# A change to a kernel

A Trainium2 kernel in raw Bass. Each change is traced through the code before it is run; then its result is given, and at the end why.

## The inputs

From the reference program:

~~~python
D_MODEL = 1024
BATCH = 1
SEQ = 512
DEPTH = 2
NORM_EPS = 1e-6
D_FF = 2816
D_MIX = D_MODEL
MLA_HEADS = 8
MLA_NOPE_DIM = 64
MLA_ROPE_DIM = 32
MLA_V_DIM = 64
MLA_QK_DIM = MLA_NOPE_DIM + MLA_ROPE_DIM
MLA_Q_RANK = 256
MLA_KV_RANK = 128
MLA_WIDTH = MLA_HEADS * MLA_V_DIM
ROPE_THETA = 10000.0
Q_BLOCK = 128
CONV_WIDTH = D_MIX // 4
CONV_KERNEL = 31
HY_WIDTH = D_MIX - MLA_WIDTH - CONV_WIDTH
HY_ORDER = 2
HY_SHORT_KERNEL = 3
HY_EMB_DIM = 33
HY_FILTER_DIM = 64
HY_FAST_DECAY_PCT = 0.3
HY_SLOW_DECAY_PCT = 1.5
HY_DECAY_TARGET = 1e-2
HY_FILTER_OUT = HY_ORDER * 2 * HY_WIDTH
IN_MLA_Q = MLA_Q_RANK
IN_MLA_KV = MLA_KV_RANK
IN_MLA_KPE = MLA_ROPE_DIM
IN_CONV = 2 * CONV_WIDTH
IN_HY = (HY_ORDER + 1) * HY_WIDTH
OFF_Q = 0
OFF_KV = OFF_Q + IN_MLA_Q
OFF_KPE = OFF_KV + IN_MLA_KV
OFF_CONV = OFF_KPE + IN_MLA_KPE
OFF_HY = OFF_CONV + IN_CONV
IN_COLS = OFF_HY + IN_HY
DEPTH_2 = 1
MEM_LEN = 256
HEAD_DIM = 64
NSA_HEADS = 16
NSA_KV_GROUPS = 4
CMP_LEN = 32
CMP_STRIDE = 16
def setup_inputs(seed=0):
    out = dict(first_inputs(seed))
    for name, value in second_inputs(seed + 1).items():
        if name != "x":
            out[name + "_2"] = value
    return out
def setup_inputs(seed=0):
    import zlib
    import numpy as np
    out = dict(_drawn_inputs(seed))
    spreads = {}
    factors = {'conv_ln_b': 2.895,
     'hy_filt_freq': 5.54,
     'g_mix_2': 3.128,
     'cmp_pos_k_2': 64.0,
     'cmp_pos_v_2': 64.0,
     'b_rg_a_2': 33.855,
     'b_rg_i_2': 8.0,
     'g_mem_2': 8.0,
     'g_mlp_2': 10.204,
     'g_final_2': 8.065,
     'conv_b_2': 3.632}
    for name, (base, spread) in spreads.items():
        noise = np.random.default_rng([zlib.crc32(name.encode()), seed]).standard_normal(out[name].shape)
        drawn = base * np.exp(spread * noise) if base else spread * noise
        out[name] = __import__('jax').numpy.asarray(drawn.astype(out[name].dtype))
    for name, factor in factors.items():
        out[name] = (out[name] * factor).astype(out[name].dtype)
    return out
~~~

## The kernel

This version passes the check below. Parts that the changes do not touch are left out, as marked.

~~~python
import itertools
import math
from contextlib import ExitStack
import numpy as np
import concourse.bass as bass
from concourse import mybir
F32 = mybir.dt.float32
F32R = mybir.dt.float32r
I32 = mybir.dt.int32
ALU = mybir.AluOpType
ACT = mybir.ActivationFunctionType
AX = mybir.AxisListType
P = 128
T = 512
TB = T // P
# ... lines 16 to 21 left out
HEADS, NOPE, ROPE, VDIM = 8, 64, 32, 64
QK = NOPE + ROPE
QRANK, KVRANK = 256, 128
TAPS = 31
CONVC = 256
HYC = 256
# ... lines 28 to 31 left out
HD = 64
NCMP = (T - 32) // 16 + 1
# ... lines 34 to 42 left out
RING = 4
# ... lines 44 to 58 left out
    for layer in range(DEPTH):
# ... lines 60 to 73 left out
        for part in parts:
# ... lines 75 to 100 left out
    before = FIRST[s - 1] if s else 0
# ... lines 102 to 121 left out
def build(nc, d):
# ... lines 123 to 125 left out
    with ctx:
        base0 = (nc.sbuf_base + 31) // 32 * 32
        def place(name, shape, dt, at):
            return nc.alloc_sbuf_tensor_at(name, shape, dt, offset=base0 + at)
        K1 = 1024
        KB2 = T * 4
        X_AT, U_AT, RING_AT = 0, 16 * K1, 48 * K1
        H_AT = 96 * K1
        TMP_AT = 144 * K1
        ROPE_AT = 166 * K1
        SMALL_AT = 170 * K1
        x = place("x", [P, KC, T], F32, X_AT)
        u_hi = place("u_hi", [P, KC, T], F32R, U_AT)
        u_lo = place("u_lo", [P, KC, T], F32R, U_AT + 16 * K1)
        w_raw = [place(f"w_raw{i}", [P, SLOT], F32, RING_AT + i * SLOT * 4) for i in range(RING)]
        w_hi = [place(f"w_hi{i}", [P, SLOT], F32R, RING_AT + (4 + i) * SLOT * 4) for i in range(SPLIT)]
        w_lo = [place(f"w_lo{i}", [P, SLOT], F32R, RING_AT + (6 + i) * SLOT * 4) for i in range(SPLIT)]
        h_hi = place("h_hi", [P, 12, T], F32R, H_AT)
        h_lo = place("h_lo", [P, 12, T], F32R, H_AT + 24 * K1)
        sq = [place(f"sq{i}", [P, T], F32, TMP_AT + i * KB2) for i in range(2)]
        std = place("std", [P, T], F32, TMP_AT + 2 * KB2)
        rinv = place("rinv", [P, T], F32, TMP_AT + 3 * KB2)
# ... lines 148 to 153 stand in the diff
        at = SMALL_AT + (ncols * 4 + 31) // 32 * 32
        ident = place("ident", [P, P], F32, at)
        ones = place("ones", [P, P], F32, at + 512)
        rot = place("rot", [P, P], F32, at + 1024)
        mx, nb, sums, e0, ri = (place(name, [P, 8, 8], F32, at + 1536 + 256 * k)
                                for k, name in enumerate(("mx", "nb", "sums", "e0", "ri")))
        weighed, inverse = mx[:, 0, :], nb[:, 0, :]
        mxc, sumc, ric, floors = (place(name, [P, 8], F32, at + 1536 + 5 * 256 + 32 * k)
                                  for k, name in enumerate(("mxc", "sumc", "ric", "floors")))
        assert at + 1536 + 5 * 256 + 4 * 32 <= 175 * K1
        R_AT = 175 * K1
        def mid(name, shape, at, dt=F32):
            return place(name, shape, dt, at)
# ... lines 167 to 170 left out
        tails = place("tails", [P, 8, SLOT], F32, RING_AT)[:, :, KC * P:SLOT]
        hy, y_conv = tails[:, 0:6, :], tails[:, 6:8, :]
# ... lines 173 to 179 left out
        f_sum = mid("f_sum", [P, 2, 2, HYC], R_AT + 8 * K1)
        f_front = mid("f_front", [P, 2, HYC], R_AT + 12 * K1)
# ... lines 182 to 184 left out
        fsum = mid("fsum", [P, TB, 2, HYC], R_AT + 16 * K1)
        fdif = mid("fdif", [P, TB, 2, HYC], R_AT + 24 * K1)
        dft = mid("dft", [P, 2, 2, 2, T // 2], R_AT)
        spec = mid("spec", [P, 2, 2, 2, 2, HYC], R_AT + 16 * K1)
        odds = [mid(f"odds{i}", [P, T], H_AT + 12 * K1 + 512 + 2 * i * K1) for i in range(2)]
        idft = mid("idft", [P, 2, 2, T], U_AT + 8 * K1)
        idft0 = [mid(f"idft0{j}", [P, 2, T], TMP_AT + (4 + 5 * j) * KB2) for j in range(2)]
# ... lines 192 to 250 left out
        psum = ctx.enter_context(nc.psum_tensor("psum", [P, 8 * T], F32))
        banks = [psum[:, T * i:T * i + T] for i in range(8)]
# ... lines 253 to 262 left out
        def sem(name):
            return ctx.enter_context(nc.semaphore(name))
# ... lines 265 to 270 left out
        sq_ready = sem("sq_ready")
        sq_used = sem("sq_used")
        sum_done = sem("sum_done")
        rinv_ready = sem("rinv_ready")
        gate_ready = sem("gate_ready")
        hid_full = sem("hid_full")
        u_full = sem("u_full")
# ... lines 278 to 282 left out
        vec_ready = sem("vec_ready")
        act_ready = sem("act_ready")
# ... lines 285 to 307 left out
        c_less = sem("c_less")
        c_exp = sem("c_exp")
        c_norm = sem("c_norm")
        c_turned = sem("c_turned")
        c_taken = sem("c_taken")
        o_taken = sem("o_taken")
        consts_in = sem("consts_in")
# ... lines 315 to 320 stand in the diff
        f_prod = sem("f_prod")
        turn_done = sem("turn_done")
        turn_taken = sem("turn_taken")
        fwd_done = sem("fwd_done")
        odd_taken = sem("odd_taken")
        even_taken = sem("even_taken")
        first_tables_in = sem("first_tables_in")
# ... lines 328 to 344 left out
        def col(name, layer, k, rows=P):
            c = places[(name, layer) if layer is not None else name] + k
            return cols[0:rows, c:c + 1]
# ... lines 348 to 401 left out
        def _(sp):
            sp.dma_start(x[:, :, :], d["xt"]).then_inc(consts_in, 16)
            sp.dma_start(cols[:, :], d["cols"]).then_inc(consts_in, 16)
            sp.dma_start(ident[:, :], d["ident"]).then_inc(consts_in, 16)
            n = 0
            for k, first, count in plan:
                src = d[f"w{k}"]
                def load(j, i=None):
# ... lines 410 to 412 left out
                    index = first + j if i is None else i * RING + (first + j)
# ... lines 414 to 430 left out
        def _(pool):
            n = 0
            for k, first, count in plan:
                def split(j, i=None):
# ... lines 435 to 448 left out
                    for q in range(PIECES):
                        part = slice(q * size, q * size + size)
                        ins = pool.tensor_tensor(lo[:, part], raw[:, part], hi[:, part].bitcast(F32), ALU.subtract)
                    ins.then_inc(w_split, 1)
# ... lines 453 to 463 left out
        def _(pe):
# ... lines 465 to 485 left out
            def norm(tiles, size=T, split=True, m=None):
                m = w.bank() if m is None else m
                out = open_bank(m)
                for c in range(tiles):
                    pe.wait_ge(sq_ready, w.sq + 1)
                    pe.matmul(out[:, 0:size], ones[:, :], sq[w.sq % 2][:, 0:size], start=(c == 0),
                              stop=(c == tiles - 1)).then_inc(sq_used, 1)
# ... lines 493 to 497 left out
            def norm_x(split=True):
# ... lines 499 to 501 left out
                pe.wait_ge(sq_used, w.sq)
                pe.matmul(out[:, :], ones[:, :], std[:, :], start=True, stop=True).then_inc(sum_done, 1)
# ... lines 504 to 536 left out
            def filter_products(layer, at):
                if 1 <= at < 4:
# ... lines 539 to 545 left out
                    pe.matmul(banks[4 + l % 2][0:HYF, :], lhs, rhs, start=True, stop=True).then_inc(f_prod, 1)
# ... lines 547 to 614 left out
            def pairs(units):
# ... lines 616 to 626 left out
                for s in range(steps + 2):
# ... lines 628 to 634 left out
                    if now and now[0][0]["i"] == 0:
# ... lines 636 to 638 left out
                        for t in range(TB):
                            pe.matmul(score_c[:, 2 * CPAD * t:2 * CPAD * t + 2 * CPAD], q2[:, hp, P * t:P * t + P],
                                      k_cmp[:, g, :, :].rearrange("p e n -> p (e n)"), start=True, stop=True,
                                      skip_group_check=True)
# ... lines 643 to 651 left out
                    def project(gap, gaps):
                        nonlocal at
                        end = FIRST[s] + CHUNKS[s] * (gap + 1) // gaps if s < steps else at
                        for g in range(at, end):
# ... lines 656 to 662 left out
                            pe.matmul(bank[:, :], hi[:, c, :], u_hi[:, c, :], start=(c == 0), stop=False,
                                      skip_group_check=True)
                            pe.matmul(bank[:, :], hi[:, c, :], u_lo[:, c, :], start=False, stop=False,
                                      skip_group_check=True)
                            mm = pe.matmul(bank[:, :], lo[:, c, :], u_hi[:, c, :], start=False, stop=(c == KC - 1),
                                           skip_group_check=True)
# ... lines 669 to 711 left out
                    if last:
                        if first:
                            pe.wait_ge(o_taken, w.item)
                            g = last[0][0]["head"] // (HEADS2 // GROUPS)
                            pe.matmul(pair_out[:, :], v_cmp[:, g, :, :].rearrange("p e c -> p (e c)"),
                                      pt_c[:, :, :].rearrange("p c q -> p (c q)"), start=True, stop=False,
                                      skip_group_check=True)
                        pe.wait_ge(g_taken, turns)
                        for b in range(2):
                            for c in range(groups):
                                end = b == 1 and c == groups - 1
                                for e, (u, k) in enumerate(last):
                                    mm = pe.matmul(pair_out[u["rows"], P * u["i"]:P * u["i"] + P], u["v"][b][c],
                                                   pt2[:, (2 * e + b) * groups + c, :], start=False, stop=end,
                                                   skip_group_check=True)
# ... lines 727 to 741 left out
            def mixer(layer):
# ... lines 743 to 753 left out
                v0 = w.vec
# ... lines 755 to 758 left out
                def turn(o):
# ... lines 760 to 763 left out
                    else:
                        pe.wait_ge(vec_ready, v0 + 4)
# ... lines 766 to 809 left out
                for j in range(2):
                    pe.wait_ge(vec_ready, v0 + j + 1)
# ... lines 812 to 817 left out
                pe.wait_ge(u_full, f0 + 2)
                for g, (a, m) in enumerate(at["rope q"]):
# ... lines 820 to 826 left out
                pe.matmul(banks[7][0:QK, :], rot[0:QK, 0:QK], hm_q[0:QK, 3, :], start=True,
# ... lines 828 to 830 left out
                pe.wait_ge(u_full, f0 + 3)
                for t, (a, m) in enumerate(at["v"]):
# ... lines 833 to 844 left out
                for g, m in enumerate(at["turned q"]):
                    out = open_bank(m)
                    wait_taken(pe, at["rope q"][g][1])
                    pe.matmul(out[:, :], rot[:, :], htmp[g][:, :], start=True, stop=True).then_inc(rope_turned, 1)
                def sums_of_squares(out, tiles=2, first=True, last=True):
                    for c in range(tiles):
                        pe.wait_ge(sq_ready, w.sq + 1)
                        pe.matmul(out[:, :], ones[:, :], sq[w.sq % 2][:, :], start=(first and c == 0),
                                  stop=(last and c == tiles - 1), skip_group_check=True).then_inc(sq_used, 1)
# ... lines 854 to 859 stand in the diff
                        if s == 2:
                            pe.wait_ge(tables_in, 16 * (layer + 1))
                        mm = back(1, c, j, banks[3 + 2 * c])
                        if j == 1:
                            mm.then_inc(back_done, 1)
                    elif s == 7:
# ... lines 866 to 886 stand in the diff
                pe.wait_ge(even_taken, 4 * layer + 4)
                pe.wait_ge(vec_ready, v0 + 7)
                attention(mla_units(), beside_slot)
                w.full += 8
                w.act += 8
                w.vec += 15
                w.split += 8
                late = (6, 7, 4, 5, 0, 1, 2, 3)
                halves = {}
                def half(j, begin, end):
                    n = w.n + j
                    if begin == 0:
                        pe.wait_ge(w_split, n + 1)
                        halves[j] = open_bank(w.m + j)
                    hi, lo = weights(n, KC)
                    for i in range(begin, end):
                        if j == 0:
                            u_arrives(i)
                        c, out = late[i], halves[j][:, :]
                        pe.matmul(out, hi[:, c, :], u_hi[:, c, :], start=(i == 0), stop=False, skip_group_check=True)
                        pe.matmul(out, hi[:, c, :], u_lo[:, c, :], start=False, stop=False, skip_group_check=True)
                        mm = pe.matmul(out, lo[:, c, :], u_hi[:, c, :], start=False, stop=(i == KC - 1),
                                       skip_group_check=True)
# ... lines 910 to 913 left out
                sums_of_squares(banks[5], 1, first=False)
# ... lines 915 to 929 left out
            pe.wait_ge(vec_ready, 1)
            w.vec += 1
            w.loads += 2
            for layer in range(DEPTH):
                norm_x()
                ffn(PARTS, 2, STEPS1, layer)
                if layer == 0:
                    w.vec += 2
# ... lines 938 to 972 left out
            for k in range(2):
# ... lines 974 to 977 left out
                for tc in range(2):
                    for c in range(KC):
                        for q, (a_, b_) in enumerate(((mem_hi, hi), (mem_lo, hi), (mem_hi, lo))):
                            mm = pe.matmul(out[:, P * tc:P * tc + P], a_[:, c, P * tc:P * tc + P], b_[:, c, :],
                                           start=(c == 0 and q == 0), stop=(c == KC - 1 and q == 2),
                                           skip_group_check=True)
                mm.then_inc(gemm_done, 1)
            kx_ready = w.m - 1
            def cross(k):
                if k < 8:
                    hp, i = divmod(k, TB)
                    if k == 0:
                        for m in range(kx_ready - 5, kx_ready + 1):
                            wait_taken(pe, m)
                        pe.wait_ge(vec_ready, w.vec)
                    else:
                        pe.wait_ge(x_exp, 2 * k)
                    for e in range(2):
                        r = slice(HD * e, HD * e + HD)
                        pe.matmul(score_x[e][:, 0:MEM], qx[r, hp, P * i:P * i + P], kx[r, hp, :], start=True, stop=True,
                                  skip_group_check=True).then_inc(x_full, 1)
                if 3 <= k < 11:
# ... lines 1000 to 1004 left out
                    for c in range(2):
                        for e in range(2):
                            h = 2 * hp + e
                            mm = pe.matmul(out_x[HD * e:HD * e + HD, P * i:P * i + P], vx[:, c, HD * h:HD * h + HD],
                                           ptx[j % 2][:, 2 * e + c, :], start=(c == 0), stop=(c == 1),
                                           skip_group_check=True)
# ... lines 1011 to 1020 left out
            for side in range(2):
# ... lines 1022 to 1034 left out
                pe.wait_ge(vec_ready, w.vec)
# ... lines 1036 to 1104 left out
        def _(act):
# ... lines 1106 to 1113 left out
            def to_high(dst):
                act.wait_ge(u_full, w.full + 1)
                act.activation(dst, full[w.split % 3][:, 0:dst.shape[-1]], ACT.Copy).then_inc(u_hi_ready, 1)
                w.full += 1
                w.split += 1
            def norm(srcs, dim, ready, highs=None, size=T, between=None, m=None):
                for c, s in enumerate(srcs):
                    ready(c)
                    if w.sq >= 2:
                        act.wait_ge(sq_used, w.sq - 1)
                    act.activation(sq[w.sq % 2][:, 0:size], s, ACT.Square).then_inc(sq_ready, 1)
# ... lines 1125 to 1128 left out
                act.wait_ge(sq_used, w.sq)
                if w.norm:
                    act.wait_ge(rinv_ready, w.norm)
# ... lines 1132 to 1170 left out
            def ffn(parts, per, steps=None, layer=0):
                at = 0
                for p, part in enumerate(parts):
                    first = 0
                    def chunk(i, c):
# ... lines 1176 to 1187 left out
                        act.activation(dst, htmp[c % 2][:, :], ACT.Copy).then_inc(h_hi_ready, 1)
# ... lines 1189 to 1219 left out
            def filter_sines(layer, at):
                if at == 0 and layer == 0:
# ... lines 1222 to 1224 left out
                    for k, (table, angle) in enumerate(((sinq, f_a), (cosq, f_n))):
                        act.wait_ge(vec_ready, w.vec + k + 1)
                        for r in range(0, P, 32):
                            ins = act.activation(table[r:r + 32, :], angle[NOPE:QK, :], ACT.Sin)
                        ins.then_inc(act_ready, 1)
# ... lines 1230 to 1246 left out
            def take_spectrum(layer, part):
                for j in range(2):
# ... lines 1249 to 1251 left out
                    act.activation(odds[j][:, :], banks[4 + 2 * j][:, :], ACT.Copy).then_inc(spec_odd, 1)
            def attention(units, beside_slot):
                u0, p0 = w.unit, w.part
                for s in range(len(units) + TURN):
                    if s >= TURN:
# ... lines 1257 to 1260 left out
                        for b in range(len(u["v"])):
                            act.wait_ge(t_full, p + b + 1)
                            nch, rows = len(u["chunks"]), u["chunks"][0][1]
                            act.activation(u["pt"][k % 4][0:rows, b, 0:nch, :],
                                           turned[(p + b) % 2][0:rows, 0:P * nch]
                                           .rearrange("p (c q) -> p c q", q=P), ACT.Copy).then_inc(t_taken, 1)
                    if s < len(units):
# ... lines 1268 to 1273 left out
                        act.activation(keep[:, 0:n], sc[:, 0, 0:n], ACT.Exp, bias=nb[:, j, 0:1],
                                       scale=u["scale"], accum_out=sums[:, j, 0:1]).then_inc(exp_done, 1)
# ... lines 1276 to 1279 left out
            def pairs(units):
# ... lines 1281 to 1284 left out
                for s in range(steps + 2):
# ... lines 1286 to 1311 left out
                    if groups == 1:
                        act.wait_ge(c_turned, units[2 * s - 2]["head"] // 2 + 1)
                        act.activation(pt_c[:, :, :], pair_turned[0:2 * CPAD, :].rearrange("p (c q) -> p c q", q=P),
                                       ACT.Copy).then_inc(c_taken, 1)
                    for e in range(2):
                        for g in range((groups + 1) // 2 * e, (groups + 1) // 2 if e == 0 else groups):
                            act.wait_ge(g_turned, turns + 1)
                            act.activation(pt2[:, 4 * g:4 * g + 4, :],
                                           pair_turned[:, :].rearrange("p (c q) -> p c q", q=P),
                                           ACT.Copy).then_inc(g_taken, 1)
                            turns += 1
                        if e == 0 and s < steps and units[2 * s]["i"] == 0:
                            act.wait_ge(c_less, units[2 * s]["head"] // 2 + 1)
                            act.activation(prob_c[:, :], prob_c[:, :], ACT.Exp, scale=HD ** -0.5).then_inc(c_exp, 1)
                        if s < steps:
# ... lines 1327 to 1333 left out
                            for b in range(2):
                                act.activation(keep[b][:, 0:n_], sc[:, b, 0:n_], ACT.Exp, bias=nb[:, j, b:b + 1],
                                               scale=u["scale"], accum_out=sums[:, j, b:b + 1])\
# ... lines 1337 to 1343 left out
            def mixer(layer):
# ... lines 1345 to 1349 left out
                v0 = w.vec
# ... lines 1351 to 1360 left out
                def square(src):
                    if w.sq >= 2:
                        act.wait_ge(sq_used, w.sq - 1)
                    act.activation(sq[w.sq % 2][:, :], src, ACT.Square).then_inc(sq_ready, 1)
# ... lines 1365 to 1377 left out
                def take_turned(o):
                    for b in range(2):
                        act.wait_ge(turn_done, 4 * layer + 2 * o + b + 1)
                        act.activation(HYENA[o][1][:, 2 * b:2 * b + 2, :].rearrange("p t c -> p (t c)"), banks[4 + b][:, :],
                                       ACT.Copy).then_inc(turn_taken, 1)
                def take_odd(o, j):
# ... lines 1384 to 1388 left out
                    act.activation(HYENA[o][0][j][:, :], banks[4 + 2 * j][:, :], ACT.Copy).then_inc(odd_taken, 1)
# ... lines 1390 to 1396 left out
                for name, dim, used in (("norm q", QRANK, 1), ("norm kv", KVRANK, 0)):
                    act.wait_ge(sq_used, w.sq - used)
                    act.wait_ge(rinv_ready, w.norm)
                    m = at[name]
                    take(std[:, :], ring[m % 4][:, :], m, ACT.Sqrt, scale=1.0 / dim, bias=col("eps", None, 0))
                    w.norm += 1
                w.full += 3
                for g, (a, m) in enumerate(at["rope q"]):
# ... lines 1405 to 1409 left out
                for t, (a, m) in enumerate(at["v"]):
                    small_done(a)
                    take(v_all[:, t, :], ring[m % 4][:, :], m)
                for hp in range(0, HEADS, 2):
                    for dst, (a, m) in zip((k_all, q_all), at["plain"][hp:hp + 2]):
                        small_done(a)
                        act.activation(dst[0:NOPE, hp, :], ring[m % 4][0:NOPE, :], ACT.Copy)
                        take(dst[0:NOPE, hp + 1, :], ring[m % 4][NOPE:P, :], m)
                def deviation(src, used, dim):
                    act.wait_ge(sq_used, used)
# ... lines 1420 to 1425 stand in the diff
                i0, sq0 = w.item, w.sq
                def squared_tile(t):
                    act.wait_ge(o_taken, i0 + t + 1)
                    square(y_mla[:, t, :])
                def beside_slot(s):
                    if s < 6:
                        h = s + 2
                        act.wait_ge(rope_put, 3 * layer + 3)
                        act.activation(q_all[NOPE:QK, h, :], htmp[h // 4][ROPE * (h % 4):ROPE * (h % 4) + ROPE, :],
                                       ACT.Copy).then_inc(act_ready, 1)
                    elif s in (8, 10):
# ... lines 1437 to 1451 stand in the diff
                        act.wait_ge(vec_ready, v0 + 14 + s - 27)
                        act.activation(y_conv[:, s - 27, :], y_conv[:, s - 27, :], ACT.Silu,
                                       bias=col("ln_b", layer, s - 27)).then_inc(act_ready, 1)
                    elif s == 29:
                        for t in range(2):
                            act.wait_ge(act_ready, w.act + 7 + t)
                            square(y_conv[:, t, :])
# ... lines 1459 to 1469 stand in the diff
                w.act += 8
                w.split += 4
                for c in range(4):
                    to_high(u_hi[:, c, :])
                w.n += 8
                w.m += 8
# ... lines 1476 to 1480 left out
            w.vec += 1
# ... lines 1482 to 1490 left out
            u0 = w.full
            norm([x[:, c, :] for c in range(KC)], D, lambda c: act.wait_ge(u_full, u0 - KC + c + 1), high_tiles())
# ... lines 1493 to 1497 left out
            act.activation(lamt[:, 1, :], lamt[:, 0, :], ACT.Exp, scale=-1.0).then_inc(act_ready, 1)
            w.act += 2
            w.vec += 1
            v0 = w.vec
            for t in range(KC):
# ... lines 1503 to 1505 left out
                if t >= 2:
                    act.wait_ge(vec_ready, v0 + t - 1)
# ... lines 1508 to 1510 left out
                if t >= 1:
                    act.wait_ge(vec_ready, v0 + t)
# ... lines 1513 to 1520 left out
                act.activation(th[:, :], rs[:, :], ACT.Tanh, scale=lamt[:, 7, t:t + 1]).then_inc(act_ready, 1)
                act.wait_ge(act_ready, w.act + 1)
                act.activation(sqt[:, :], th[:, :], ACT.Sqrt).then_inc(act_ready, 1)
# ... lines 1524 to 1538 left out
                elif t == 6:
                    act.wait_ge(mem_scaled, 1)
                    act.activation(mem_hi[:, :, :], mem_t[:, :, :], ACT.Copy).then_inc(mem_high, 1)
            w.vec += KC
            act.wait_ge(vec_ready, w.vec)
# ... lines 1544 to 1558 left out
            def cross(k):
                if 2 <= k < 10:
# ... lines 1561 to 1564 left out
                    act.activation(ptx[j % 2][:, :, :], turned_x[:, :].rearrange("p (c q) -> p c q", q=P),
                                   ACT.Copy).then_inc(x_taken, 1)
                if k < 8:
                    for e in range(2):
# ... lines 1569 to 1572 left out
                        act.activation(prob_x[x_ % 6][:, :], score_x[e][:, 0:MEM], ACT.Exp, bias=nb[:, x_ % 8, 0:1],
                                       scale=HD ** -0.5, accum_out=sums[:, x_ % 8, 0:1]).then_inc(x_exp, 1)
            for side in range(2):
                if side == 1:
                    act.wait_ge(vec_ready, w.vec)
                for k in range(2):
# ... lines 1579 to 1581 left out
                    for half in range(2):
                        rows = slice(HD * half, HD * half + HD)
                        act.activation(c_dup[0:HD, 2 * k + half, :], src[rows, :], ACT.Copy)
                        ins = act.activation(c_dup[HD:P, 2 * k + half, 0:T - 1], src[rows, 1:T], ACT.Copy)
                    ins.then_inc(taken[m % 4], 1)
# ... lines 1587 to 1647 left out
            for c in range(KC):
                act.activation(u_hi[:, c, :], y2[:, c, :], ACT.Copy).then_inc(u_hi_ready, 1)
# ... lines 1650 to 1656 left out
        def _(dve):
            w = Walk()
            links = [0]
            def step(ins):
                links[0] += 1
                ins.then_inc(dve_link, 1)
                return links[0]
            def link(ins):
                dve.wait_ge(dve_link, step(ins))
# ... lines 1666 to 1669 left out
            def arrived(ins):
                w.vec += 1
                return ins.then_inc(vec_ready, 1)
            def norm(srcs, gains, outs=None, lows=None, highs=None, size=T, signal=None, gathered=False, m=None,
# ... lines 1674 to 1679 left out
                else:
                    dve.wait_ge(root_in, root)
                if w.full:
                    dve.wait_ge(u_full, w.full)
                if w.hid:
                    dve.wait_ge(hid_full, w.hid)
                dve.reciprocal(rinv[:, 0:size], std[:, 0:size]).then_inc(rinv_ready, 1)
                w.norm += 1
                dve.wait_ge(rinv_ready, w.norm)
                count = len(srcs)
                for c in range(count + 1):
                    if c < count:
# ... lines 1692 to 1697 left out
                        dve.scalar_tensor_tensor(out, srcs[c], gains(c), rinv[:, 0:size], ALU.mult,
                                                 ALU.mult).then_inc(signal or u_full, 1)
# ... lines 1700 to 1711 left out
            def pass_over_x(scale, gains=None, over_operands=False):
                def scaled(c):
                    if w.split + c >= 3:
                        dve.wait_ge(u_ready, w.split + c - 2)
                    if w.hid:
                        dve.wait_ge(hid_full, w.hid)
                    dve.tensor_scalar(full[(w.split + c) % 3][:, :], x[:, c, :], gains(c), None,
                                      ALU.mult).then_inc(u_full, 1)
# ... lines 1720 to 1923 left out
                        dve.tensor_scalar(nb[:, j, 0:1], mx[:, j, 0:1], -u["scale"], None, ALU.mult)\
# ... lines 1925 to 1942 left out
            def pairs(units, take_tile):
# ... lines 1944 to 1949 left out
                for s in range(steps + 2):
# ... lines 1951 to 1975 left out
                        dve.scalar_tensor_tensor(nb[:, j, 0:2], mx[:, j, 0:2], -u["scale"],
                                                 floors[:, 2 * u["i"]:2 * u["i"] + 2], ALU.mult, ALU.min)\
# ... lines 1978 to 1982 left out
                    for b in extras:
# ... lines 1984 to 1987 left out
                        if kind == "q":
# ... lines 1989 to 1991 left out
                            dve.tensor_tensor(q2[:, t, :], out, sq[0][:, :], ALU.add).then_inc(taken[m % 4], 1)
# ... lines 1993 to 2024 left out
            def mixer(layer):
                def c(name, k, rows=P):
                    return col(name, layer, k, rows)
# ... lines 2028 to 2032 left out
                dve.reciprocal(inverse[:, 0:4], ring[m_sum % 4][:, 0:4]).then_inc(taken[m_sum % 4], 1)
                at = mixer_banks(w)
                v0 = w.vec
# ... lines 2036 to 2039 left out
                def convolve(count):
                    for t, tap in itertools.islice(taps, count):
                        src, acc = conv_pad[:, t, tap:tap + T], y_conv[:, t, :]
                        dve.wait_ge(dve_link, last[t])
                        if tap == 0:
                            ins = dve.tensor_scalar(acc, src, c("conv_w", TAPS * t), c("conv_b", t), ALU.mult, ALU.add)
                        else:
                            ins = dve.scalar_tensor_tensor(acc, src, c("conv_w", TAPS * t + tap), acc,
# ... lines 2048 to 2059 left out
                def shorten(k):
# ... lines 2061 to 2067 left out
                    dve.scalar_tensor_tensor(hy[:, h, 0:T - 1], src[:, 1:T], c("short_w", 3 * h + 2),
                                             hy[:, h, 0:T - 1], ALU.mult, ALU.add).then_inc(taken[m % 4], 1)
                def through(o, j):
# ... lines 2071 to 2075 left out
                    dve.wait_ge(vec_ready, w.vec)
# ... lines 2077 to 2088 left out
                def gated(o, ch):
                    dve.wait_ge(vec_ready, w.vec)
# ... lines 2091 to 2100 left out
                    ins = dve.scalar_tensor_tensor(tmp, parity(hy[:, k, :]), weighed[:, k:k + 1],
                                                   src[:, :].rearrange("p (r q) -> p r q", r=2), ALU.mult, ALU.add)
                    if o == 0:
                        ins.then_inc(taken[m % 4], 1)
# ... lines 2105 to 2109 left out
                def rope(i, raw, cos, sin, turned_, mark=None):
# ... lines 2111 to 2115 left out
                    ins = dve.tensor_tensor(t2, turned_, sin, ALU.mult)
                    if mark is None:
                        ins.then_inc(rope_taken, 1)
                        dve.wait_ge(rope_taken, layer + 1)
                    else:
                        ins.then_inc(taken[mark % 4], 1)
# ... lines 2122 to 2152 left out
                norm([hm_q[:, t, :] for t in range(2)], lambda t: c("g_q", t), outs=[qn[:, t, :] for t in range(2)],
                     m=at["norm q"])
                norm([hm_q[:, 2, :]], lambda t: c("g_kv", 0), outs=[kvn[:, 0, :]], m=at["norm kv"])
# ... lines 2156 to 2158 left out
                rope(0, hm_q[0:QK, 3, :], cosq[0:QK, :], sinq[0:QK, :], banks[7][0:QK, :])
# ... lines 2160 to 2162 left out
                through(1, 0)
                through(1, 1)
                for g in range(2):
                    m = at["turned q"][g]
                    rope(1 + g, htmp[g][:, :], cosq[:, :], sinq[:, :], ring[m % 4][:, :], m)
                dve.wait_ge(rope_put, 3 * layer + 2)
                for h in range(2):
# ... lines 2170 to 2186 stand in the diff
                                      ALU.subtract).then_inc(u_ready, 1)
                    w.split += 1
                def beside_slot(s):
                    if s < 5:
                        convolve(2)
                    elif s in (6, 8):
# ... lines 2193 to 2223 stand in the diff
                w.full += 2
                for t in range(2):
                    low(4 + t, y_conv[:, t, :])
                norm([y_mla[:, k, :] for k in range(4)], lambda k: c("g_out", k),
                     lows=[u_lo[:, k, :] for k in range(4)], highs=[u_hi[:, k, :] for k in range(4)],
                     root=4 * layer + 4)
                pass_over_x(1.0, lambda k: col("g_ffn2", layer, k), over_operands=True)
            arrived(dve.memset(ones[:, :], 1.0))
            dve.wait_ge(consts_in, 16 * 3)
            w.loads += 2
            pass_over_x(None, lambda k: col("g_ffn1", 0, k))
            for layer in range(DEPTH):
                ffn(PARTS, 2, None, STEPS1, layer)
                mixer(layer)
                ffn(PARTS, 2, (lambda k: col("g_ffn1", layer + 1, k)) if layer < DEPTH - 1 else None)
            norm(x_tiles(), lambda c: col("g_final1", None, c), outs=x_tiles(), gathered=True)
# ... lines 2240 to 2246 left out
            link(dve.reciprocal(t_, t_))
# ... lines 2248 to 2257 left out
            w.vec += 1
            dve.sem_inc(vec_ready, 1)
            n0, m0, v0 = w.n, w.m, w.vec
# ... lines 2261 to 2274 left out
            for t in range(KC):
# ... lines 2276 to 2297 left out
                if t in (4, 5):
                    for c in range(4 * (t - 4), 4 * (t - 4) + 4):
                        ins = dve.scalar_tensor_tensor(mem_t[:, c, :], mem_t[:, c, :], col("g_mem", None, c),
                                                       rinv[:, 0:MEM], ALU.mult, ALU.mult)
                    if t == 5:
                        ins.then_inc(mem_scaled, 1)
# ... lines 2304 to 2338 left out
            def shifted(side, half):
                for i in range(8 * half, 8 * half + 8):
                    ins = dve.tensor_scalar(c_blk[:, i, :, :], c_dup[:, :, 2 * i:2 * i + 16 * (NCMP - 1) + 1:16],
# ... lines 2342 to 2456 left out
        for part in PARTS:
# ... lines 2458 to 2485 left out
    for part in PARTS2:
# ... lines 2487 to 2546 left out
~~~

## The check

Each version is built for the chip and then run in the instruction-level simulator with its race detector on. The run must end, and the outputs must be finite and agree with the reference within bounds. A version can fail by a data race, a semaphore race, a deadlock, NaN or inf, wrong values, a read of memory that it has not written, or a refusal by the build. The simulator fills memory that was never written with NaN and refuses most reads of bytes that still belong to an earlier tile.

## Change 1, to the kernel above

~~~diff
--- before.py
+++ after.py
@@ -148,6 +148,8 @@
         full = [place(f"full{i}", [P, T], F32, TMP_AT + (4 + i) * KB2) for i in range(3)]
         sg = [place(f"sg{i}", [P, T], F32, TMP_AT + (7 + i) * KB2) for i in range(2)]
         htmp = [place(f"htmp{i}", [P, T], F32, TMP_AT + (9 + i) * KB2) for i in range(2)]
+        diag = place("diag", [P, TB, P], F32, TMP_AT + 2 * KB2)
+        root4, inv4 = (place(name, [P, TB], F32, TMP_AT + 3 * KB2 + 64 * e) for e, name in enumerate(("root4", "inv4")))
         cosq = place("cosq", [P, T], F32, ROPE_AT)
         sinq = place("sinq", [P, T], F32, ROPE_AT + KB2)
         cols = place("cols", [P, ncols], F32, SMALL_AT)
@@ -315,6 +317,9 @@
         small_in = sem("small_in")
         tables_in = sem("tables_in")
         mean_done = sem("mean_done")
+        inverse_in = sem("inverse_in")
+        diag_in = sem("diag_in")
+        spread_done = sem("spread_done")
         root_in = sem("root_in")
         f_in = sem("f_in")
         decay_in = [sem(f"decay_in{i}") for i in range(2)]
@@ -854,6 +859,18 @@
                         w.sq += 1
                     if last:
                         w.norm += 1
+                def sums_as_columns(out):
+                    for c in range(2):
+                        pe.wait_ge(sq_ready, w.sq + 1)
+                        for t in range(TB):
+                            mm = pe.matmul(out[:, t:t + 1], sq[w.sq % 2][:, P * t:P * t + P], ones[:, 0:1],
+                                           start=(c == 0 and t == 0), stop=(c == 1), skip_group_check=True)
+                        mm.then_inc(sq_used, 1)
+                        w.sq += 1
+                def spread(i, out):
+                    pe.wait_ge(diag_in, 3 * layer + i)
+                    pe.matmul(out[:, :], ones[:, :], diag[:, :, :].rearrange("p t n -> p (t n)"), start=True, stop=True,
+                              skip_group_check=True).then_inc(spread_done, 1)
                 def beside_slot(s):
                     if s in (2, 3, 4, 5):
                         c, j = divmod(s - 2, 2)
@@ -866,21 +883,23 @@
                         pe.wait_ge(act_ready, w.act + 6)
                     elif s == 12:
                         pe.wait_ge(vec_ready, v0 + 8)
-                        sums_of_squares(banks[3])
+                        sums_as_columns(banks[3])
                     elif s == 15:
                         pe.wait_ge(vec_ready, v0 + 11)
                         for t in range(2):
                             mm = pe.matmul(banks[5][:, :], ones[:, :], y_conv[:, t, :], start=(t == 0), stop=(t == 1))
                         mm.then_inc(mean_done, 1)
                     elif s == 20:
-                        pe.wait_ge(root_in, 4 * layer + 1)
-                        sums_of_squares(banks[3])
+                        pe.wait_ge(u_full, w.full + 2)
+                        sums_as_columns(banks[3])
                     elif s == 26:
                         pe.wait_ge(vec_ready, v0 + 13)
                         sums_of_squares(banks[5], last=False)
                     elif s == 31:
-                        pe.wait_ge(root_in, 4 * layer + 2)
-                        sums_of_squares(banks[3])
+                        pe.wait_ge(vec_ready, v0 + 15)
+                        sums_as_columns(banks[3])
+                    elif s in (17, 24, 35):
+                        spread((17, 24, 35).index(s) + 1, banks[3])
                     elif s == 33:
                         sums_of_squares(banks[5], 1, first=False, last=False)
                 pe.wait_ge(odd_taken, 4 * layer + 4)
@@ -1420,6 +1439,19 @@
                     act.wait_ge(rinv_ready, w.norm)
                     act.activation(std[:, :], src, ACT.Sqrt, scale=1.0 / dim, bias=col("eps", None, 0)).then_inc(root_in, 1)
                     w.norm += 1
+                def columns_root(src, used, dim):
+                    act.wait_ge(sq_used, used)
+                    act.wait_ge(inverse_in, roots[0])
+                    act.activation(root4[:, :], src[:, 0:TB], ACT.Sqrt, scale=1.0 / dim, bias=col("eps", None, 0))\
+                        .then_inc(root_in, 1)
+                def diagonals():
+                    roots[0] += 1
+                    act.wait_ge(inverse_in, roots[0])
+                    act.wait_ge(spread_done, roots[0] - 1)
+                    for t in range(TB):
+                        ins = act.activation(diag[:, t, :], ident[:, :], ACT.Copy, scale=inv4[:, t:t + 1])
+                    ins.then_inc(diag_in, 1)
+                roots = [3 * layer]
                 def high(c, src, full_at):
                     act.wait_ge(u_full, full_at)
                     act.activation(u_hi[:, c, :], src, ACT.Copy).then_inc(u_hi_ready, 1)
@@ -1437,15 +1469,20 @@
                         act.wait_ge(vec_ready, v0 + 8 + (s - 8) // 2)
                         square(hy[:, 4 + (s - 8) // 2, :])
                     elif s == 13:
-                        deviation(banks[3][:, :], sq0 + 2, HYC)
+                        act.wait_ge(rinv_ready, w.norm)
+                        columns_root(banks[3], sq0 + 2, HYC)
+                    elif s in (15, 34):
+                        diagonals()
                     elif s in (17, 18):
                         act.wait_ge(vec_ready, v0 + 12 + s - 17)
                         square(y_conv[:, s - 17, :])
                     elif s == 21:
-                        deviation(banks[3][:, :], sq0 + 4, CONVC)
+                        columns_root(banks[3], sq0 + 4, CONVC)
                     elif s in (22, 23):
                         act.wait_ge(back_done, 2 * (layer + 1))
                         high(s - 16, hy[:, s - 18, :], w.full + s - 21)
+                        if s == 22:
+                            diagonals()
                     elif s in (24, 25):
                         squared_tile(s - 24)
                     elif s in (27, 28):
@@ -1459,11 +1496,12 @@
                     elif s == 31:
                         squared_tile(2)
                     elif s == 32:
-                        deviation(banks[3][:, :], sq0 + 8, CONVC)
+                        columns_root(banks[3], sq0 + 8, CONVC)
                 attention(mla_units(), beside_slot)
                 squared_tile(3)
                 for t in range(2):
                     high(4 + t, y_conv[:, t, :], w.full + 3 + t)
+                act.wait_ge(spread_done, 3 * layer + 3)
                 deviation(banks[5][:, :], w.sq, 512)
                 w.full += 4
                 w.vec += 15
@@ -2170,17 +2208,11 @@
                     ins = dve.tensor_copy(q_all[NOPE:QK, h, :], htmp[0][ROPE * h:ROPE * h + ROPE, :])
                 arrived(ins)
                 def scaled(tile, gain):
-                    return dve.scalar_tensor_tensor(tile, tile, gain, rinv[:, :], ALU.mult, ALU.mult)
-                def inverted(i, quarter):
-                    part = slice(P * quarter, P * quarter + P)
-                    if quarter == 0:
-                        dve.wait_ge(root_in, 4 * layer + i)
-                        dve.wait_ge(u_full, w.full)
-                        dve.wait_ge(vec_ready, w.vec)
-                    ins = dve.reciprocal(rinv[:, part], std[:, part])
-                    if quarter == 3:
-                        ins.then_inc(rinv_ready, 1)
-                        w.norm += 1
+                    return dve.scalar_tensor_tensor(tile, tile, gain, banks[3][:, :], ALU.mult, ALU.mult)
+                def inverted(i):
+                    dve.wait_ge(root_in, 4 * layer + i)
+                    dve.wait_ge(diag_in, 3 * layer + i - 1)
+                    dve.reciprocal(inv4[:, :], root4[:, :]).then_inc(inverse_in, 1)
                 def low(c, src):
                     dve.wait_ge(u_hi_ready, w.split + 1)
                     dve.tensor_tensor(u_lo[:, c, :], src, u_hi[:, c, :].bitcast(F32),
@@ -2193,31 +2225,31 @@
                         gated(1, (s - 6) // 2)
                     elif s in (5, 7, 9, 10, 11, 12, 13):
                         convolve(1)
-                    elif s in (14, 15, 17, 18):
-                        inverted(1, (14, 15, 17, 18).index(s))
+                    elif s == 14:
+                        inverted(1)
                     elif s == 16:
                         dve.wait_ge(mean_done, layer + 1)
                         for t in range(2):
                             arrived(dve.scalar_tensor_tensor(y_conv[:, t, :], banks[5][:, :], -1.0 / CONVC,
                                                              y_conv[:, t, :], ALU.mult, ALU.add))
-                    elif s in (19, 20):
-                        dve.wait_ge(rinv_ready, w.norm)
-                        scaled(hy[:, s - 15, :], c("g_out", s - 13)).then_inc(u_full, 1)
+                    elif s in (18, 19):
+                        dve.wait_ge(spread_done, 3 * layer + 1)
+                        scaled(hy[:, s - 14, :], c("g_out", s - 12)).then_inc(u_full, 1)
                         w.full += 1
-                    elif s in (22, 23, 24, 25):
-                        inverted(2, s - 22)
+                    elif s == 22:
+                        inverted(2)
                     elif s in (26, 27):
-                        dve.wait_ge(rinv_ready, w.norm)
+                        dve.wait_ge(spread_done, 3 * layer + 2)
                         arrived(scaled(y_conv[:, s - 26, :], c("ln_g", s - 26)))
                     elif s in (28, 29):
                         low(s - 22, hy[:, s - 24, :])
-                    elif s in (33, 34, 35, 36):
-                        inverted(3, s - 33)
+                    elif s == 33:
+                        inverted(3)
                 attention(mla_units(), lambda tile, src: dve.tensor_copy(y_mla[:, tile, :], src), beside_slot)
                 assert next(taps, None) is None
                 w.sq += 10
                 w.act += 8
-                dve.wait_ge(rinv_ready, w.norm)
+                dve.wait_ge(spread_done, 3 * layer + 3)
                 dve.wait_ge(act_ready, w.act)
                 for t in range(2):
                     scaled(y_conv[:, t, :], c("g_out", 4 + t)).then_inc(u_full, 1)
~~~

### Trace

1. Hunks in diff order.
 - Buffers: `diag` [P,4,128] F32 at TMP+2*KB2, the bytes of `std`; `root4`/`inv4` [P,4] at TMP+3*KB2 and +64, inside `rinv`.
 - Semaphores: `inverse_in`, `diag_in`, `spread_done`.
 - PE: `sums_as_columns` (4 one-column products per squared tile into banks[3]) and `spread` (ones times diag into banks[3]).
 - PE slots: column sums at 12, 20, 31; spreads at 17, 24, 35; waits at 20 and 31 replaced.
 - ACT: `columns_root` and `diagonals`; roots at 13, 21, 32; diagonals at 15, 22, 34; a `spread_done` wait before the last `deviation`.
 - DVE: `inverted(i)` is one [P,4] reciprocal at 14, 22, 33; `scaled` reads banks[3]; hy scaling moves to 18, 19; waits become `spread_done`.

2. Sizes and arithmetic. `diag` takes 4*128*4 = 2048 bytes, exactly KB2. `root4` and `inv4` take 16 bytes each, 64 apart. Column sum: stationary `sq[:, P*t:P*t+P]`, moving `ones[:, 0:1]`, so out[p,t] = sum over k of sq[k, 128t+p]. Spread: out[m, 128t+n] = sum over p of ones[p,m]*diag[p,t,n] = inv4[n,t]. That is position 128t+n on every partition, the value the old `rinv` held. Sqrt keeps scale 1/dim and the eps bias.

3. Start flags. c=0,t=0 starts and clears the bank's bits. t=1,2,3 find them clear and overwrite; the four c=1 products find them set and add. The Trainium skill's PSUM page gives this rule for a `first_mm` on the first matmul and disjoint columns, so no partial sum is lost. `spread` starts with one 512-column product, one bank exactly.

4. Operand legality. DVE `scaled` has one PSUM tensor (banks[3]), one SBUF tile and a [P,1] gain. ACT takes a [P,1] scale on a Copy from SBUF. DVE reciprocal is SBUF to SBUF. All ordinary forms.

5. First norm, layer 0. ACT squares hy at 8 and 10. PE at 12 consumes two, `sq_used` reaches sq0+2. ACT at 13 waits it and `inverse_in` 0, then writes root4, root_in = 1. DVE at 14 waits root_in 1 and diag_in 0, inverse_in = 1. ACT at 15 sets roots[0]=1, waits inverse_in 1 and spread_done 0, diag_in = 1. PE at 17 waits diag_in 1, spread_done = 1. DVE at 18, 19 waits it. No cycle.

6. Do root4 and diag overwrite live `rinv` or `std`? ACT waits `rinv_ready, w.norm`, so the last reciprocal, std's reader, is finished. The reads of rinv in norm kv stand ahead of the gated work whose vec_ready v0+8 and v0+9 ACT awaited at 8 and 10; DVE is a strict FIFO. Both overlays are safe there.

7. Second norm. PE at 20: has DVE finished reading banks[3]? `pe.wait_ge(u_full, w.full + 2)` counts the two hy scalings if PE's w.full already holds the three from norm q and kv. The increment of three is in left-out lines. The printed `w.full += 8` after attention equals 2 hy + 2 conv + 4 mla, so the three must be added elsewhere; ACT adds its three before attention. The squares waited on come from slot 16's results and would not give this order alone. ACT at 21 waits sq0+4 and inverse_in 1; DVE at 22 waits root_in 2, diag_in 1; ACT's diagonals at 22 wait inverse_in 2; PE at 24; DVE at 26, 27 wait spread_done 2.

8. ACT at 22 waits on DVE's slot 22. DVE's slot 22 waits for root_in 2 from ACT's slot 21. ACT's printed exp precedes the end of its slot, so DVE's own attention needs for that slot can be met. No cycle is visible.

9. Third norm. DVE's 26 and 27 raise v0+14 and v0+15. PE at 31 waits v0+15, so both banks[3] reads are over. Squares by then: 2+2+2 (24, 25)+2 (29) = 8, matching `sq0 + 8` at ACT 32. DVE at 33 waits root_in 4l+3 and diag_in 3l+2; ACT at 34 waits inverse_in 3l+3; PE at 35 waits diag_in 3l+3. Layer 1 starts from roots[0]=3 and root_in 4, consistent.

10. Do slots 34 (ACT) and 35 (PE) exist? ACT loops `len(units) + TURN`, with 8 heads times 4 blocks = 32 units; TURN is left out. TURN of at least 3 is needed. Earlier, ACT reached only 32 and PE 33, though DVE already used 36. Nothing printed contradicts it.

11. Counters. Removed rinv_ready increments go together with ACT's and DVE's w.norm steps; PE's helper also drops its own. root_in still rises 4 per layer, so `root=4 * layer + 4` holds.

12. Removed waits on u_full and vec_ready in `inverted`. hy at 18 must be complete: ACT's squares waited vec_ready v0+8, v0+9, and PE, root, inverse, diag and spread follow from them. y_conv at 26 is covered likewise by slots 17, 18. After attention, `act_ready` covers the Silu. inv4 is rewritten only after `diag_in`; root4 only after `inverse_in`; diag only after `spread_done`.

13. Tail. ACT waits spread_done 3l+3 before `deviation` writes std over diag, so PE's read of diag is over. DVE's later rinv reciprocal follows its own spread_done wait, hence after ACT's reads of inv4.

14. Banks[3] now stays live past attention: DVE's last `scaled` reads it there. PE goes on to `half`, opening `ring[(w.m + j) % 4]`. If banks[3] is in ring, `open_bank` need not cover this DVE read, because `scaled` raises u_full and no `taken`. Later j follow j=0's `u_arrives(i)`; if the first call reaches i=2,3, tiles 4 and 5 arrive only after `low(4 + t)`, behind both reads. Left open: the bank of j=0 and the calls at 910-913. No printed line shows a collision.

15. Weighing. The handshakes close in number and order, and the arithmetic matches. The riskiest new access is the post-attention DVE read of banks[3] against PE's `half`; the printed line closing it for later banks is `u_arrives(i)` for j=0, partly on unseen calls. Next come TURN and PE's w.full. The forecast is a pass with moderate confidence; a failure would most likely be a race on bank 3.

Verdict before the run: it passes the check (chance of passing: 66 in 100).

### Result

The version failed with a data race.

~~~text
PsumBankConflict: PSUM bank conflict (core 0): DVE READ(psum) and the earlier PE WRITE(psum) both use PSUM bank 3, partitions 0-31, and nothing orders them: the earlier instruction is PE instruction #6542 and engine DVE is only synchronized with PE instructions through #6536.
Prior Instruction I-10923 :  PE Matmult out=[dt.float32@psum_set+1536:[[4096, 128], [1, 512]]] in=[dt.float32r@u_hi_50_set+3584:[[4096, 128], [1, 512]], dt.float32r@w_lo0_58_set+896:[[1536, 128], [1, 128]]] start_tensor_calc=False stop_tensor_calc=False tile_size=(128, 128) tile_position=(0, 0) 
Current Instruction I-23113 : DVE TensorScalarPtr wait:S[act_ready]>=18 out=[dt.float32@tails_95_set+10240:[[12288, 128], [1, 512]]] in=[dt.float32@tails_95_set+10240:[[12288, 128], [1, 512]], dt.float32@cols_78_set+258:[[416, 128], [1, 1]], dt.float32@psum_set+1536:[[4096, 128], [1, 512]]] op0=AluOpType.mult reverse0=False op1=AluOpType.mult reverse1=False apply_transpose=False is_tensor_scalar_addr=False is_scalar_tensor_tensor=True is_tensor_tensor_scan=False negate_second_output=False  update:S[u_full]++1
~~~

## Trying a fix

Step 14 found this: offset 1536 is bank 3, PE #6542 is `half`'s `lo` product for c=7, i=1, ahead of tiles 4 and 5, and the DVE read is the post-attention `scaled`. PE must await both reads, `u_full` at `f0 + 7`, before any `half`.

~~~diff
--- before.py
+++ after.py
@@ -907,4 +907,5 @@
                 pe.wait_ge(vec_ready, v0 + 7)
                 attention(mla_units(), beside_slot)
+                pe.wait_ge(u_full, f0 + 7)
                 w.full += 8
                 w.act += 8
~~~

`f0 + 3` covers norm q and kv; two hy and two conv scalings make `f0 + 7`, so both bank 3 reads precede `half`. They need only the third spread and the Silu results, all raised before PE's wait, so no cycle appears. The remaining risks are a left-out rebinding of `f0` and a second fault hidden in layer 1 or the tail. A pass is more likely than not. Chance of passing: 84 in 100.

The patched version passed the check.

The run confirms that `f0 + 7` orders both reads ahead of `half`; the version was not run on a chip. It cures the fault, giving up the overlap of those reads with `half`'s first products. Only the product that opens bank 3 needs the wait, and the lines that say which `j` opens it are left out. "They need only" is false: both scalings also follow DVE's `attention`. The binding of `f0` is left out.

## Why change 1 failed

The Trainium skill's PSUM page gives the rule: a TensorE write and a VectorE read of one bank and quadrant at the same time collide. On a chip the product with `start=(i == 0)` could also overwrite inverses that DVE still needs. Before the change `scaled` took them from `rinv` in SBUF, where no PE product can write, so opening a ring bank could not disturb them.

The trace in hindsight. Step 14 found the right pair and named what it left open: the bank of j = 0 and the left-out calls. The weak point is its condition that the first call reaches i = 2, 3. The signature `half(j, begin, end)` allows the products to be split over calls, and `late` begins with 6 and 7, the hy tiles. Even a call that went on to tiles 4 and 5 would have issued the opening product before it waited for them, so that condition could protect later banks and never the first one opened.

"No printed line shows a collision" put the burden the wrong way, since an order between two engines needs a wait that can be pointed to. Step 15 ranked this access as the likeliest failure, yet still forecast a pass.

To carry over. When an operand moves from SBUF to a PSUM bank that also serves a ring, find each last read of it and the wait that holds back the next product opened in that bank, starting from the first products issued, not from later ones.
